# A change to a kernel

A Trainium2 kernel in raw Bass for eight cores. Each change is traced through the code before it is run; then its result is given, and at the end why.

## The inputs

From the reference program:

~~~python
D_MODEL = 1024
BATCH = 8
SEQ = 2048
DEPTH = 2
DEC_BATCH = 128
DEC_SEQ = 8
PAST_LEN = 16384
PAGE_SIZE = 128
H_A = 4
DV_A = D_MODEL // 2 // H_A
DK_A = DV_A // 2
GLA_LOWRANK = 16
GLA_TAU = 16.0
H_B = 4
DV_B = D_MODEL // 2 // H_B
DK_B = 128
H_C = 4
DK_C = D_MODEL // H_C
DV_C = 2 * DK_C
D_FF = ((8 * D_MODEL // 3 + 127) // 128) * 128
CHUNK = 64
ROPE_BASE = 10000.0
EPS = 1e-6
N_EVEN = (DEPTH + 1) // 2
N_ODD = DEPTH // 2
EVEN_SPLITS = (H_A * DK_A, H_A * DK_A, H_A * DV_A, H_A * DV_A, GLA_LOWRANK, H_B * DK_B, H_B * DK_B, H_B * DV_B, H_B * DV_B)
EVEN_IN = sum(EVEN_SPLITS)
ODD_SPLITS = (H_C * DK_C, H_C * DK_C, H_C * DV_C, H_C * DV_C)
ODD_IN = sum(ODD_SPLITS)
kernel_name = 'hybrid_gla_hgrn2_retnet_macaron_decode_step'
def setup_inputs(seed: int = 0) -> dict:
    key = jax.random.key(seed)
    ks = jax.random.split(key, 20)
    def nrm(k, shape, scale):
        return jax.random.normal(k, shape, jnp.float32) * scale
    return {
        'x_prompt': nrm(ks[0], (BATCH, SEQ, D_MODEL), 1.0),
        'x_sample': nrm(ks[1], (DEC_BATCH, DEC_SEQ, D_MODEL), 1.0),
        'state_gla': nrm(ks[2], (N_EVEN, DEC_BATCH, H_A, DK_A, DV_A), 0.5),
        'state_hgrn': nrm(ks[3], (N_EVEN, DEC_BATCH, H_B, DK_B, DV_B), 0.5),
        'state_ret': nrm(ks[4], (N_ODD, DEC_BATCH, H_C, DK_C, DV_C), 0.5),
        'norm_w': 1.0 + nrm(ks[5], (DEPTH, 6, D_MODEL), 0.05),
        'ffn_w_gate': nrm(ks[6], (DEPTH, 2, D_MODEL, D_FF), D_MODEL ** -0.5),
        'ffn_w_up': nrm(ks[7], (DEPTH, 2, D_MODEL, D_FF), D_MODEL ** -0.5),
        'ffn_w_down': nrm(ks[8], (DEPTH, 2, D_FF, D_MODEL), D_FF ** -0.5),
        'even_w_in': nrm(ks[9], (N_EVEN, D_MODEL, EVEN_IN), D_MODEL ** -0.5),
        'gla_w_gate2': nrm(ks[10], (N_EVEN, GLA_LOWRANK, H_A * DK_A), GLA_LOWRANK ** -0.5),
        'gla_b_gate': nrm(ks[11], (N_EVEN, H_A * DK_A), 0.1),
        'gla_norm_w': 1.0 + nrm(ks[12], (N_EVEN, DV_A), 0.05),
        'hgrn_lb_table': nrm(ks[13], (DEPTH + 1, H_B * DK_B), 0.5),
        'hgrn_norm_w': 1.0 + nrm(ks[14], (N_EVEN, DV_B), 0.05),
        'even_w_out': nrm(ks[15], (N_EVEN, H_A * DV_A + H_B * DV_B, D_MODEL), (H_A * DV_A + H_B * DV_B) ** -0.5),
        'odd_w_in': nrm(ks[16], (N_ODD, D_MODEL, ODD_IN), D_MODEL ** -0.5),
        'ret_norm_w': 1.0 + nrm(ks[17], (N_ODD, DV_C), 0.05),
        'odd_w_out': nrm(ks[18], (N_ODD, H_C * DV_C, D_MODEL), (H_C * DV_C) ** -0.5),
    }
~~~

## The kernel

This version passes the check below. Parts that the changes do not touch are left out, as marked.

~~~python
import numpy as np
import concourse.bass as bass
import concourse.mybir as mybir
from concourse.bass_utils import run_bass_kernel_spmd
F32, BF16 = mybir.dt.float32, mybir.dt.bfloat16
AF = mybir.ActivationFunctionType
ALU = mybir.AluOpType
D = 1024
NTOK = 2176
DFF = 2816
PAST = 16384
EPS = 1e-6
NCORE = 8
GAMMA = [1.0 - 2.0 ** (-5.0 - h) for h in range(4)]
BLOCKS = [[[0, 1, 16], [2, 3, 4]], [[5, 6, 7], [8, 9, 10]], [[11, 12, 13], [14, 15]]]
NB = 384
SAMPLE = 16
NWS = 10
NWD = 8
NE = 6
LAG = 7
NS0 = 3
def block_of(g, t):
    return 0 if t in BLOCKS[g][0] else 1
def cols_of(g, t):
    i = BLOCKS[g][block_of(g, t)].index(t)
    return slice(i * 128, (i + 1) * 128)
def width(g, b):
    return 128 * len(BLOCKS[g][b])
def late_width(g, b):
    return width(g, b) + 128 * (((g, b) == (2, 1)) - ((g, b) == (0, 0)))
def width_at(g, b, l, late):
    return late_width(g, b) if l and late else width(g, b)
def attn_tiles(g, b):
    return sorted(BLOCKS[g][b], key=lambda t: (t != SAMPLE, t))
def tiles_of(g):
    return BLOCKS[g][0] + BLOCKS[g][1]
def norm_before(g, l, i):
    if i > 0:
        return (g, l, i - 1)
    return (g, 0, 5) if l else None
def summed(g, l, i):
    return i in (1, 5)
def weave(mains, steps):
    steps = list(steps)
    for m in mains:
        yield m
        if steps:
            yield from steps.pop(0)
    for s in steps:
        yield from s
MAINS = ("er", "ev", "eqb", "eq", "ek", "eg", "ox", "og", "ov")
def make_order():
    order = []
    add = order.append
    def squares(g, l, i, b, kc):
        return ("sq", g, l, i, b, kc)
    def apply(g, l, i, b, kcs):
        return [("ap", g, l, i, b, kc) for kc in kcs]
    def pre_norm(g, l, i, b):
        return [[("st", g, l, i, b)], apply(g, l, i, b, range(4)), apply(g, l, i, b, range(4, 8))]
    def norms(g, l, i, b):
        steps = [[("st", g, l, i, b)]]
        if (l, i) == (1, 5):
            steps += [apply(g, l, i, b, range(4)), apply(g, l, i, b, range(4, 8)) + [("yout", g, b)]]
            if g < 2:
                steps += [[("xin", g + 1, b)], [squares(g + 1, 0, 0, b, kc) for kc in range(8)]] + pre_norm(g + 1, 0, 0, b)
            return steps
        nxt = (g, 1, 0) if i == 5 else (g, l, i + 1)
        for k0 in range(0, 8, 2):
            steps.append([x for kc in (k0, k0 + 1) for x in (("ap", g, l, i, b, kc), squares(*nxt, b, kc))])
        return steps + pre_norm(*nxt, b)
    def ffn(g, l, f, steps, lag=LAG):
        def gu(j, b):
            return ("gu", g, l, f, j, b)
        def dn(m, b):
            units = [("dn", g, l, f, m, b), squares(g, l, 4 * f + 1, b, m)]
            return units + [("xpre", g + 1, b)] if (l, f, m) == (1, 1, 7) and g < 2 else units
        order.extend(weave([gu(j, 0) for j in range(lag)], steps))
        for j in range(lag, 22):
            order.extend([gu(j, 0), gu(j - lag, 1)])
        for m in range(8):
            order.extend(dn(m, 0))
            if m < lag:
                add(gu(22 - lag + m, 1))
        chain = norms(g, l, 4 * f + 1, 0)
        for m in range(8):
            order.extend(dn(m, 1))
            if chain:
                order.extend(chain.pop(0))
        for c in chain:
            order.extend(c)
        return norms(g, l, 4 * f + 1, 1)
    def outproj(g, l, steps=()):
        order.extend(x for y in weave([[("op", g, l, m, 0), squares(g, l, 3, 0, m)] for m in range(8)], [[s] for s in steps]) for x in y)
        chain = norms(g, l, 3, 0)
        for m in range(8):
            order.extend([("op", g, l, m, 1), squares(g, l, 3, 1, m)])
            if chain:
                order.extend(chain.pop(0))
        for c in chain:
            order.extend(c)
        return norms(g, l, 3, 1)
    def gla_proj(g, b):
        tiles = BLOCKS[g][b]
        values = [[("ev", g, 0, t)] for t in tiles]
        values[-2].append(("eg", g, 0, 0, b))
        values[-1].append(("eg", g, 0, 1, b))
        gates = [[("er", g, h, b)] for h in range(4)]
        gates[0].append(("et", g, 0, 0, b))
        gates[1].append(("et", g, 0, 1, b))
        return [[("elr", g, b)]] + values + gates + [[(k, g, c, b)] for c in range(2) for k in ("eq", "ek")]
    def hgrn_proj(g, b):
        mains = [[("eg", g, 1, c, b)] for c in range(4)] + [[("ev", g, 1, t)] for t in BLOCKS[g][b]]
        mains += [[("eqb", g, c, b)] for c in range(4)] + [[("er", g, h, b)] for h in range(4, 8)]
        for c in range(4):
            mains[c + 1].append(("ef", g, c, b))
            mains[c + 2].append(("et", g, 1, c, b))
            mains[c + 3].append(("ey", g, c, b))
            mains[max(c + 4, len(mains) - 6 + c)].append(("em", g, c, b))
        return mains
    def even_attn(g, mx, b):
        steps = []
        tiles = attn_tiles(g, b)
        for n, t in enumerate(tiles):
            steps.append([("ea", g, mx, t)])
            steps.append([("eb", g, mx, t)] + ([("ez", g, mx, t)] if t < SAMPLE else []))
            if n and tiles[n - 1] < SAMPLE:
                steps[-2].append(("ec", g, mx, tiles[n - 1]))
        steps.append([("ec", g, mx, tiles[-1])])
        if g == 2 and b == 1:
            steps[-1].append(("estore", g, mx))
        return steps
    def with_states(g, l, seq):
# ... lines 135 to 138 left out
        for j in range(16):
            units += [[("os", g, p, j, 0)] + ([("on", g, p, j + 1)] if j < 15 else []), [("os", g, p, j, 1)]]
        mains = sum(1 for u in seq if u[0] in MAINS) - 3
        out, n, done = [], 0, 0
# ... lines 143 to 170 left out
    def even(g, steps):
        before, seq = steps, []
        for b in range(2):
            for mx, proj in enumerate((gla_proj, hgrn_proj)):
                seq.extend(x for y in weave(proj(g, b), [[c] for c in before]) for x in y)
                before = even_attn(g, mx, b)
        order.extend(with_states(g, 0, seq) if g else with_even_states(seq))
        return before
    def odd_proj(g, h, b):
        mains = ([[("ox", g, h, w, v, b)] for w in range(2) for v in range(2)]
                 + [[("ov", g, h, t)] for t in BLOCKS[g][b]] + [[("og", g, h, d, b)] for d in range(4)])
        mains[2].insert(0, ("orot", g, h, 0, b))
        mains[5].insert(0, ("orot", g, h, 1, b))
        return mains
# ... lines 185 to 203 left out
        before, seq = steps, []
# ... lines 205 to 218 left out
    order.extend(squares(0, 0, 0, 0, kc) for kc in range(8))
# ... lines 220 to 259 left out
def wd_of(u):
    return ("dn",) + u[1:5] if u[0] == "dn" else None
class Plan:
    RINGS = {"A": (0, 1), "B": (2, 3), "C": (4, 5), "F": (0, 1, 2)}
    @staticmethod
    def rings(u):
        if u[0] == "gu":
            return "AB"
        if u[0] == "dn":
            return "C"
        if u[0] in ("er", "elr", "eg", "eqb", "eq", "ek", "ev", "og", "ox", "ov", "op"):
            return "F"
        return ""
    def __init__(self):
        self.order = make_order()
        self.ws, self.ws_end = [], {}
        self.ws_place, self.bank = {}, {}
        turn = {r: 0 for r in self.RINGS}
        for u in self.order:
            for c in ws_of(u):
                if c not in self.ws_place:
# ... lines 281 to 287 left out
class Sig:
    def __init__(self, nc, name, known, step):
        self.sem, self.known, self.step, self.n, self.at = nc.alloc_semaphore(name), known, step, 0, {}
    def tick(self, key):
        self.n += self.step
        self.at[key] = self.n
        return self.sem, self.step
    def value(self, key):
        return self.known[key] if self.known is not None else self.step
class Eng:
    def __init__(self, e):
        self.e, self.seen = e, {}
    def wait_ge(self, sig, key):
        v = sig.value(key)
        if self.seen.get(sig, 0) < v:
            self.seen[sig] = v
            self.e.wait_ge(sig.sem, v)
def _consts():
# ... lines 306 to 308 left out
    pos = np.concatenate([np.arange(2048), np.tile(PAST + np.arange(8), 16)]).astype(np.float32)
# ... lines 310 to 341 left out
CONST_SHAPES = dict(ident=[128, 128], ones=[128, 128], rope=[128, 2, NTOK], mask0=[128, 2, 128],
                    scanm=[128, 2, NB], epsr=[3, 4, 2, 128], dmt=[128, 4, 2, 128], dkc=[128, 4, 2], bm=[128, 16],
                    hm=[128, 2])
IN_SHAPES = dict(
# ... lines 346 to 350 left out
OUT_SHAPES = dict(yT=[D, NTOK], gla_p=[4, 64, 128], hgrn_p=[4, 128, 128], ret_p=[4, 256, 512],
                  gla_s=[16, 4, 64, 128], hgrn_s=[16, 4, 128, 128], ret_s=[16, 4, 256, 512])
def build(known=None):
    nc = bass.Bass("TRN2", target_bir_lowering=False)
    P = Plan()
    dr = {}
    for k, shp in IN_SHAPES.items():
        dr[k] = nc.dram_tensor(k, shp, F32, kind="ExternalInput").ap()
    for k, shp in CONST_SHAPES.items():
        dr[k] = nc.dram_tensor("c_" + k, shp, F32, kind="ExternalInput").ap()
    for k, shp in OUT_SHAPES.items():
        dr[k] = nc.dram_tensor(k, shp, F32, kind="ExternalOutput").ap()
    scr_ret = nc.dram_tensor("scr_ret", [4, 256, 512], F32, kind="Internal").ap()
    pk_x = nc.dram_tensor("pk_x", [128, 8, 128], F32, kind="Internal").ap()
    pk_q = nc.dram_tensor("pk_q", [4, 128, 2, 128], BF16, kind="Internal").ap()
    pk_v = nc.dram_tensor("pk_v", [4, 128, 512], BF16, kind="Internal").ap()
    pk_k = nc.dram_tensor("pk_k", [4, 128, 256], BF16, kind="Internal").ap()
    pk_g = nc.dram_tensor("pk_g", [4, 128, 4, 128], BF16, kind="Internal").ap()
    pk_o = nc.dram_tensor("pk_o", [4, 128, 512], F32, kind="Internal").ap()
    pk_h = nc.dram_tensor("pk_h", [2, 128, 4, 128], BF16, kind="Internal").ap()
    def sb(name, shape, dt):
        return nc.alloc_sbuf_tensor(name, shape, dt)
    X = [sb("X%d" % b, [128, 8, NB], F32) for b in range(2)]
    XN = [sb("XN%d" % b, [128, 8, NB], BF16) for b in range(2)]
    HB = [sb("HB%d" % b, [128, 22, NB], BF16) for b in range(2)]
    YB = [sb("YB%d" % b, [128, 8, NB], F32) for b in range(2)]
    flat = [y[:, :, :].rearrange("p a n -> p (a n)") for y in YB]
    FB, FG, TQ = ([flat[0][:, i * NB:(i + 1) * NB] for i in r] for r in ((0, 1), (2, 3), (4, 5, 6, 7)))
    FG.append(flat[1][:, 1024:1024 + NB])
    XH = [x[:, 0:16, :].rearrange("p a n -> p (a n)").bitcast(F32).rearrange("p (a n) -> p a n", a=8) for x in HB]
    ZE = [flat[1][:, i * 512:(i + 1) * 512] for i in range(2)]
    WDR = sb("WDR", [128, NWD * 22 * 128], BF16)
    WD = [WDR[:, i * 2816:(i + 1) * 2816].rearrange("p (a n) -> p a n", a=22) for i in range(NWD)]
    QE = [WDR[:, i * 1536:(i + 1) * 1536].rearrange("p (a n) -> p a n", a=4) for i in (0, 1)]
    KE = [WDR[:, i * 1536:(i + 1) * 1536].rearrange("p (a n) -> p a n", a=4) for i in (2, 3)]
    VE = [WDR[:, i * 1536:(i + 1) * 1536].rearrange("p (a n) -> p a n", a=3) for i in (4, 5)]
    KT = [WDR[:, i * 1536:(i + 1) * 1536].rearrange("p (a n) -> p a n", a=3) for i in (6, 7)]
    SE = WDR[:, 13824:14848].bitcast(F32).rearrange("p (a n) -> p a n", a=4)
    TK = [WDR[:, 12288 + i * 768:12288 + (i + 1) * 768].bitcast(F32) for i in range(2)]
    SSQ = WDR[:, 15360:15616].rearrange("p (a n) -> p a n", a=2)
    SSV, SSK = WDR[:, 15616:16128], WDR[:, 16128:16384]
    S0F = [WDR[:, 16384 + i * 2048:18432 + i * 2048].bitcast(F32).rearrange("p (a n) -> p a n", a=2) for i in range(NS0)]
    E0F = [S0F[i // 2][:, i % 2, :] for i in range(NE)]
    ROPE = [WDR[:, b * 1536:(b + 1) * 1536].bitcast(F32).rearrange("p (a n) -> p a n", a=2) for b in range(2)]
    QK = [WDR[:, 3072 + b * 1536:4608 + b * 1536].rearrange("p (a n) -> p a n", a=4) for b in range(2)]
    VR = [WDR[:, 6144 + b * 1536:7680 + b * 1536].rearrange("p (a n) -> p a n", a=3) for b in range(2)]
    SR = [WDR[:, 9216 + i * 2048:11264 + i * 2048].bitcast(F32).rearrange("p (a n) -> p a n", a=2) for i in range(2)]
    SRB = [WDR[:, 13312 + i * 1024:14336 + i * 1024].rearrange("p (a n) -> p a n", a=2) for i in range(2)]
    QKF = flat[0][:, 0:4 * NB].rearrange("p (a n) -> p a n", a=4)
    QKC = flat[0][:, 4 * NB:6 * NB].rearrange("p (a n) -> p a n", a=2)
    QKS = flat[0][:, 6 * NB:8 * NB].rearrange("p (a n) -> p a n", a=2)
    ZR = [flat[1][:, b * 4 * NB:(b + 1) * 4 * NB].rearrange("p (a n) -> p a n", a=4) for b in range(2)]
    spare = [x[:, 16:22, :].rearrange("p a n -> p (a n)") for x in HB]
    SQ, VX = spare[0][:, 0:512], [spare[0][:, 512 + 512 * i:1024 + 512 * i] for i in range(2)]
    KX = [spare[0][:, 512 + 256 * i:768 + 256 * i] for i in range(2)]
    GS = spare[0][:, 1024:1536].rearrange("p (a n) -> p a n", a=4)
    KR = spare[0][:, 1536:2304].rearrange("p (a n) -> p a n", a=3)
    S0B = [spare[1][:, 1024 * i:1024 * i + 1024].rearrange("p (a n) -> p a n", a=2) for i in range(2)]
    LR = [spare[0][0:16, 1536 + NB * b:1536 + NB * (b + 1)] for b in range(2)]
    RS = [sb("RS%d" % b, [128, NB], F32) for b in range(2)]
    TMP = [sb("TMP%d" % i, [128, NB], F32) for i in range(2)]
    SGR = sb("SGR", [128, 2 * NB], F32)
    SGT = [SGR[:, i * NB:(i + 1) * NB] for i in range(2)]
    OS = SGR[:, 0:512]
    PT = [sb("PT%d" % i, [128, 512], BF16) for i in range(2)]
    RTN = sb("RTN", [128, 1024], F32)
    RT = [RTN[:, 0:512], RTN[:, 512:1024]]
    ACC = [RTN[:, b * NB:(b + 1) * NB] for b in range(2)]
    SQF = [[x[:, 1 + 2 * i:3 + 2 * i, :].rearrange("p a n -> p (a n)").bitcast(F32) for i in range(2)] for x in XN]
    RTR = [RTN[:, b * NB:(b + 1) * NB] for b in range(2)]
    BC = [sb("BC%d" % i, [128, 3, 4], F32) for i in range(2)]
    EL = [sb("EL%d" % i, [128, 4, 16], F32) for i in range(2)]
    NOML = sb("NOML", [128, 4], F32)
    RTS = sb("RTS", [128, 128], F32)
    ST = [sb("SA", [128, 2, 128], F32), sb("SB", [128, 4, 128], F32)]
    STB = [[sb("SAb%d" % i, [128, 2, 128], BF16) for i in range(2)], [sb("SBb%d" % i, [128, 4, 128], BF16) for i in range(2)]]
    WSR = sb("WSR", [128, 2 * NWS, 8, 128], BF16)
    WS = [WSR[:, 2 * i:2 * i + 2, :, :] for i in range(NWS)]
    IDENT = sb("IDENT", [128, 128], BF16)
    ONES = sb("ONES", [128, 128], BF16)
    MASK0 = sb("MASK0", [128, 2, 128], F32)
    SCANM = sb("SCANM", [128, 2, NB], BF16)
    EPSR = sb("EPSR", [3, 4, 2, 128], BF16)
    DMT = [SGR[:, 512:768].rearrange("p (a n) -> p a n", a=2), sb("DMT1", [128, 2, 128], F32)]
    DKC = sb("DKC", [128, 4, 2], F32)
    BM = sb("BM", [128, 16], F32)
    HM = sb("HM", [128, 2], F32)
    NW = sb("NW", [128, 96], F32)
    NWH = sb("NWH", [128, 96], F32)
    W2 = sb("W2", [16, 256], BF16)
    NBG = sb("NBG", [128, 2], F32)
    GLANW = sb("GLANW", [128, 1], F32)
    HGNW = sb("HGNW", [128, 1], F32)
    RETNW = sb("RETNW", [128, 4], F32)
    LBT = sb("LBT", [128, 3, 4], F32)
    LB = sb("LB", [128, 4], F32)
    OML = sb("OML", [128, 4], F32)
    EX = [[sb("EX%d%d" % (i, b), [128, 4, 3, 4], F32) for b in range(2)] for i in range(2)]
    PS = [nc.alloc_psum_tensor("PS%d" % i, [128, 512], F32) for i in range(7)]
    PSN = 6
    PS7 = nc.alloc_psum_tensor("PS7", [128, 512], F32)
    PST, PSS = PS7[:, 0:256].bitcast(BF16), PS7[:, 256:512]
    sigs = {}
    def sig(name, step=1):
        sigs[name] = Sig(nc, name, known.get(name) if known else None, step)
        return sigs[name]
# ... lines 457 to 462 left out
    d_wd = [sig("d_wd%d" % i, 16) for i in range(NWD)]
    d_rope = [sig("d_rope%d" % b, 16) for b in range(2)]
    d_dq = [sig("d_dq%d" % i, 16) for i in range(2)]
    d_s0 = [sig("d_s0%d" % i, 16) for i in range(NS0)]
    d_e0 = [sig("d_e0%d" % i, 16) for i in range(NE)]
    d_e0o = [sig("d_e0o%d" % i, 16) for i in range(NE)]
    d_s0o = [sig("d_s0o%d" % i, 16) for i in range(NS0)]
    d_srld = [sig("d_srld%d" % i, 16) for i in range(2)]
    d_srst = [sig("d_srst%d" % i, 16) for i in range(2)]
    d_stout = sig("d_stout", 16)
# ... lines 473 to 487 left out
    def nwi(l, i, kc):
        return (l * 6 + i) * 8 + kc
    def qk_ready(g, mx, b):
        return (prd, ("ek", g, 1, b)) if mx == 0 else (emd, ("em", g, 3, b))
    def prompt_tiles(g, b):
        return sum(1 for t in BLOCKS[g][b] if t < SAMPLE)
    def block_done(E, g, mx, b):
        if b or g:
            g2, b2 = (g, 0) if b else (g - 1, 1)
            E.wait_ge(outm, ("eb", g2, mx, attn_tiles(g2, b2)[-1]))
            if SAMPLE in BLOCKS[g2][b2]:
                E.wait_ge(s0k, ("es", g2, mx, 15))
    def state_src(mx, j):
        if mx == 0:
            return dr["sgla"][j].rearrange("(c u) d v -> (u d) c v", u=2)
        return dr["shg"][j].rearrange("h d v -> d h v")
    def earlier_tile(g, t, n):
        tiles = [x for x in tiles_of(g) if x < SAMPLE]
        i = tiles.index(t) - n
        return tiles[i] if i >= 0 else None
    def last_tile(g, b):
        return BLOCKS[g][b][-1]
    def last_ret(g, b):
        return [t for t in BLOCKS[g][b] if t < SAMPLE][-1]
    def last_prompt(g):
        return [t for t in tiles_of(g) if t < SAMPLE][-1]
    def tensor_program(engine):
        E = Eng(engine)
        mm = engine.matmul
        emptied = {}
        def take(bank, by, key):
            if bank in emptied:
                E.wait_ge(*emptied[bank])
            emptied[bank] = (by, key)
            return PS[bank] if bank < 7 else PS7
        def weights_here(u):
            slots = []
            for c in ws_of(u):
                s = P.ws_place[c]
                E.wait_ge(d_ws[s], c)
                slots.append(WS[s])
            return slots
        def normed(g, l, i, b):
            E.wait_ge(apl, ("ap", g, l, i, b, 7))
        E.wait_ge(d_constp, "w2")
        E.wait_ge(c_dve, "masks")
        for u in P.order:
            k, g = u[0], u[1]
            if k == "st":
# ... lines 537 to 563 left out
            elif k == "dn":
# ... lines 565 to 568 left out
                for j in range(22):
                    E.wait_ge(hid, ("gu", g, l, f, j, b))
                    ins = mm(py[:, 0:n], WD[m][:, j, :], HB[b][:, j, 0:n], start=j == 0, stop=j == 21)
                ins.then_inc(*dnm.tick(u))
            elif k == "op":
# ... lines 574 to 577 left out
                for kc in range(nkc):
# ... lines 579 to 581 left out
                    elif l and kc % 4 == 0:
                        E.wait_ge(ogr, ("od", g, kc // 4, b))
                        if g == 2 and b == 1:
                            E.wait_ge(*((d_hs, kc // 4) if kc < 8 else (ogr, ("sf", g, kc // 4, 1))))
                    ins = mm(py[:, 0:n], w[:, kc // 8 if l else m % 2, kc % 8, :], HB[b][:, kc, 0:n], start=kc == 0, stop=kc == nkc - 1)
                ins.then_inc(*dnm.tick(u))
            elif k in ("er", "elr", "eqb", "eq", "ek", "og", "ox") or (k == "eg" and u[2] == 1):
# ... lines 589 to 605 left out
            elif k in ("ev", "ov"):
# ... lines 607 to 609 left out
                weights_here(u)
                s0, s1 = (P.ws_place[c] for c in ws_of(u))
                ps = take(P.bank[u, "F"], pra, u)
                for kc in range(8):
# ... lines 614 to 751 left out
    def scalar_program(engine):
        E = Eng(engine)
        act = engine.activation
        for u in P.order:
# ... lines 756 to 816 left out
            elif k == "er":
                _, g, h, b = u
                n = width(g, b)
                E.wait_ge(prm, u)
                act(out=HB[b][:, h, 0:n], in_=PS[P.bank[u, "F"]][:, 0:n], func=AF.Silu).then_inc(*pra.tick(u))
            elif k == "elr":
                b = u[2]
# ... lines 824 to 890 left out
            elif k == "en":
                _, g, mx, j = u
                n = 256 if mx == 0 else 512
                E.wait_ge(d_e0[j % NE], u)
                if j >= 2:
                    E.wait_ge(s0m, ("es", g, mx, j - 2))
                act(out=S0B[j % 2][:, 0, 0:n], in_=E0F[j % NE][:, 0:n], func=AF.Copy).then_inc(*s0c.tick(u))
            elif k == "ob" and u[3] == SAMPLE:
                _, g, h, t = u
# ... lines 900 to 903 left out
            elif k == "sf" and u[3] == 0:
                _, g, p, i = u
                E.wait_ge(osd, ("os", g, p, 15, 0))
                if out_before.get(u):
                    E.wait_ge(osm, out_before[u])
# ... lines 909 to 938 left out
            elif k == "ec":
                R = RT[ec_place[u]]
# ... lines 941 to 946 left out
            elif k == "og":
                _, g, h, d, b = u
                n = width(g, b)
                E.wait_ge(prm, u)
                act(out=HB[b][:, h * 4 + d, 0:n], in_=PS[P.bank[u, "F"]][:, 0:n], func=AF.Silu).then_inc(*pra.tick(u))
            elif k == "ox":
                _, g, h, w, v, b = u
# ... lines 954 to 975 left out
                act(out=SRB[srb_place[u]][:, :, :], in_=SR[h % 2][:, :, :], func=AF.Copy).then_inc(*srb.tick(u))
            elif k == "on":
                _, g, p, j = u
                s = j % NS0
                E.wait_ge(d_s0[s], ("os", g, p, j, 0))
                before = ("os", g, p, j - 2, 0) if j >= 2 else None
                if before:
                    E.wait_ge(s0m, before)
                act(out=S0B[j % 2][:, :, :], in_=S0F[s][:, :, :], func=AF.Copy).then_inc(*s0c.tick(u))
    def vector_program(engine):
        E = Eng(engine)
        tt, ts, stt, copy = engine.tensor_tensor, engine.tensor_scalar, engine.scalar_tensor_tensor, engine.tensor_copy
        def mul(out, a, b2):
            return tt(out=out, in0=a, in1=b2, op=ALU.mult)
        def plus(out, a, b2):
            return tt(out=out, in0=a, in1=b2, op=ALU.add)
# ... lines 992 to 1012 left out
        for u in P.order:
            k, g = u[0], u[1]
            if k == "ap":
# ... lines 1016 to 1023 left out
                else:
                    w = NW if i == 3 else NWH
                    T = TMP[tmp % 2]
# ... lines 1027 to 1031 left out
            elif k == "gu":
# ... lines 1033 to 1037 left out
                    E.wait_ge(d_pg, 3)
                if u == ("gu", 0, 1, 1, 0, 0):
                    E.wait_ge(d_pk, 3)
                if u[:1] + u[3:] == ("gu", 1, 0, 0) and g == 1:
                    E.wait_ge(d_ph, l)
                mul(HB[b][:, j, 0:n], SGT[P.bank[u, "A"]][:, 0:n], PS[P.bank[u, "B"]][:, 0:n]).then_inc(*hid.tick(u))
                if u == ("gu", 0, 0, 0, 2, 1):
                    bounds()
# ... lines 1046 to 1140 left out
            elif k == "ez":
# ... lines 1142 to 1149 left out
                z = ZE[ez_place[u]].rearrange("p (a n) -> p a n", a=4)
                stt(out=z, in0=src, scalar=w[:, 0:1], in1=HB[b][:, mx * 4:mx * 4 + 4, cs], op0=ALU.mult, op1=ALU.mult).then_inc(*ozd.tick(u))
            elif k == "en":
                _, g, mx, j = u
# ... lines 1154 to 1158 left out
            elif k == "es":
# ... lines 1160 to 1168 left out
                for h in range(4):
                    c, pr = (h // 2, slice(h % 2 * 64, h % 2 * 64 + 64)) if mx == 0 else (h, slice(0, 128))
                    src = ps[pr, c * 256 + h % 2 * 128:c * 256 + h % 2 * 128 + 128] if mx == 0 else ps[:, h * 128:(h + 1) * 128]
                    v = slice(c * 128, (c + 1) * 128)
                    ins = stt(out=E0F[j % NE][pr, v], in0=src, scalar=EL[mx][pr, c, j:j + 1], in1=E0F[j % NE][pr, v], op0=ALU.mult, op1=ALU.add)
                ins.then_inc(*s0u.tick(u))
            elif k == "orot":
# ... lines 1176 to 1203 left out
            elif k == "oq":
# ... lines 1205 to 1211 left out
                for d in range(4):
                    ins = stt(out=ZR[b][:, d, cs], in0=src[:, d * 128:(d + 1) * 128], scalar=RETNW[:, d:d + 1], in1=HB[b][:, h * 4 + d, cs], op0=ALU.mult, op1=ALU.mult)
                ins.then_inc(*ozd.tick(u))
            elif k == "ob" and u[3] < SAMPLE:
# ... lines 1216 to 1231 left out
            elif k == "on":
                _, g, p, j = u
                E.wait_ge(d_ss, p)
                if j >= 2:
                    E.wait_ge(s0k, ("os", g, p, j - 2, 1))
                ts(out=KX[j % 2][:, :], in0=SSK[:, :], scalar1=BM[:, j:j + 1], scalar2=None, op0=ALU.mult).then_inc(*s0v.tick(u))
            elif k == "os":
                _, g, p, j, v = u
                s = j % NS0
                if v == 0:
                    E.wait_ge(s0m, u)
                    o = OS[:, :].rearrange("p (d n) -> p d n", d=4)[:, :, j * 8:j * 8 + 8]
                    plus(o, o, PSS[:, 0:32].rearrange("p (d n) -> p d n", d=4)).then_inc(*osd.tick(u))
                E.wait_ge(s0c, ("on", g, p, j))
                E.wait_ge(s0k, u)
                stt(out=S0F[s][:, v, :], in0=S0F[s][:, v, :], scalar=float(GAMMA[p] ** 8), in1=PS[4 + v * (p % 2)][:, :], op0=ALU.mult, op1=ALU.add).then_inc(*s0u.tick(u))
            elif k == "sf" and u[3] == 0:
                _, g, p, i = u
# ... lines 1250 to 1254 left out
    def gpsimd_program(engine):
        E = Eng(engine)
# ... lines 1257 to 1262 left out
        def load(n):
            c, s = P.ws[n], n % NWS
            if c[0] == "gu":
                _, g, l, f, j = c
                dma(out=WS[s][:, :, :, :], in_=dr["wgu"][l, f, j]).then_inc(*d_ws[s].tick(c))
            elif c[0] == "elr":
                dma(out=WS[s][:, 0, :, 0:16], in_=dr["elr"]).then_inc(*d_ws[s].tick(c))
            elif c[0] == "oo":
                dma(out=WS[s][:, :, :, :], in_=dr["owout"][c[2]].rearrange("p (a k) n -> p a k n", a=2)).then_inc(*d_ws[s].tick(c))
            else:
                w, c0 = ("ewin", c[2]) if c[0] == "e" else ("owin", c[2]) if c[0] == "o" else ("ewout", 2 * c[2])
                dma(out=WS[s][:, :, :, :], in_=dr[w][c0:c0 + 2].rearrange("a p k n -> p a k n")).then_inc(*d_ws[s].tick(c))
# ... lines 1275 to 1285 left out
        for u in P.order:
# ... lines 1287 to 1319 left out
            if u[0] == "en":
# ... lines 1321 to 1323 left out
                E.wait_ge(tbl, ("et", g, mx, nch - 1, 0))
                st = E0F[j % NE][:, 0:nch * 128].rearrange("p (c v) -> p c v", c=nch)
                engine.tensor_tensor(out=st, in0=st, in1=EL[mx][:, 0:nch, j:j + 1].broadcast_to([128, nch, 128]), op=ALU.mult).then_inc(*s0e.tick(u))
            if u[0] == "ec":
# ... lines 1328 to 1331 left out
                r, z = (x.rearrange("p (a n) -> p a n", a=4) for x in (RT[ec_place[u]], ZE[ez_place[("ez",) + u[1:]]]))
                engine.tensor_tensor(out=HB[b][:, mx * 4:mx * 4 + 4, cs], in0=z, in1=r, op=ALU.mult).then_inc(*ogt.tick(u))
            if u[0] == "od":
                _, g, h, b = u
# ... lines 1336 to 1338 left out
                for d in range(4):
                    ins = engine.tensor_tensor(out=HB[b][:, 4 * h + d, 0:n], in0=ZR[b][:, d, 0:n], in1=RTR[b][:, 0:n], op=ALU.mult)
                ins.then_inc(*ogr.tick(u))
            if u[0] == "sf" and u[3] == 1:
                _, g, p, i = u
                E.wait_ge(ors, u)
                E.wait_ge(ozd, ("sf", g, p, 0))
                for d in range(4):
                    out = GS[:, d, :] if g == 1 else HB[1][:, 4 * p + d, 256:384]
                    ins = engine.tensor_tensor(out=out, in0=OS[:, d * 128:(d + 1) * 128], in1=RTS[:, :], op=ALU.mult)
                ins.then_inc(*ogr.tick(u))
            first = u[:4] == ("gu", 0, 0, 0)
            entry = 4 if u[0] == "gu" and u[2:4] == (0, 0) else 0
            if u[0] == "gu" and u[5] == 0 and (0 <= u[4] - entry < NWD if not first else u[4] >= 6 and u[4] % 2 == 0):
                _, g, l, f, m, b = u
                m = m // 2 - 3 if first else m - entry
                if f:
# ... lines 1356 to 1360 left out
                        for h in (2, 3) if g < 2 else (3,):
                            E.wait_ge(d_srst[h % 2] if g < 2 else d_stout, (g, h, 1))
                    if g or l == 0:
                        out, n = (d_s0o, NS0) if g else (d_e0o, NE)
                        for s in range(n):
                            j = max(j for j in range(16) if j % n == s)
                            E.wait_ge(out[s], ("os", g, 2 * g - 2 + l, j, 1) if g else ("es", g, 1, j))
                    else:
                        E.wait_ge(d_pq, 3)
# ... lines 1370 to 1374 left out
    def sync_program(engine):
        E = Eng(engine)
# ... lines 1377 to 1380 left out
        def constants():
            for name, dst in (("mask0", MASK0), ("dkc", DKC), ("bm", BM), ("hm", HM), ("bg", NBG),
                              ("glanw", GLANW), ("hgnw", HGNW), ("retnw", RETNW), ("lbt", LBT)):
                dma(out=dst[tuple(slice(None) for _ in dst.shape)], in_=dr[name]).then_inc(*d_const.tick(name))
        def load_state(u):
            k, g, h, j = u[:4]
            s = j % NS0
            if k == "en":
                e = j % NE
                if h or j >= NE:
                    E.wait_ge(d_e0o[e], ("es", g, h, j - NE) if j >= NE else ("es", g, 0, max(i for i in range(16) if i % NE == e)))
                E.wait_ge(dnm, ("dn", g, 0, 0, 7, 1))
                n, nc2 = (256, 2) if h == 0 else (512, 4)
                dma(out=E0F[e][:, 0:n].rearrange("p (c v) -> p c v", c=nc2), in_=state_src(h, j)).then_inc(*d_e0[e].tick(u))
            else:
                before = s0_before.get(u)
                if before:
                    E.wait_ge(d_s0o[s], before)
                E.wait_ge(dnm, ("dn", g, h % 2, 0, 7, 1))
                dma(out=S0F[s][:, :, :], in_=dr["sret"][j, h].rearrange("(c p) v -> p c v", p=128)).then_inc(*d_s0[s].tick(u))
        def spans(g, b):
            n, c0 = 128 * prompt_tiles(g, b), BLOCKS[g][b][0] * 128
            yield slice(0, n), slice(c0, c0 + n)
            if last_tile(g, b) == SAMPLE:
                yield slice(n, n + 128), slice(2048, 2176)
        for u in P.order:
# ... lines 1407 to 1434 left out
            elif k == "orope":
                if g == 2:
                    E.wait_ge(d_ph, 1)
                    for p in range(2):
                        dma(out=HB[1][:, 4 * p:4 * p + 4, 256:384], in_=pk_h[p]).then_inc(*d_hs.tick(p))
                for b in range(2):
                    E.wait_ge(dnm, ("dn", g, 1, 0, 7, 1))
# ... lines 1442 to 1446 left out
            elif k == "park":
# ... lines 1448 to 1455 left out
                E.wait_ge(pra, ("og", g, h, 3, 0))
                dma(out=pk_g[h], in_=HB[0][:, 4 * h:4 * h + 4, 256:384]).then_inc(*d_pg.tick(h))
                E.wait_ge(scp, ("oa", g, h, SAMPLE))
                dma(out=pk_k[h], in_=KR[:, 2, :]).then_inc(*d_pk.tick(h))
                E.wait_ge(pra, ("ob", g, h, SAMPLE))
                dma(out=pk_o[h], in_=OS[:, :]).then_inc(*d_po.tick(h))
            elif k == "sload":
# ... lines 1463 to 1469 left out
                    E.wait_ge(ogr, ("sf", (p + 1) // 2, p - 1, 1))
                for dst, src in ((SSQ, pk_q[p]), (SSV, pk_v[p]), (SSK, pk_k[p]), (GS, pk_g[p]), (OS[:, :], pk_o[p])):
                    dma(out=dst, in_=src).then_inc(*d_ss.tick(p))
                for j in range(2):
                    load_state(("os", g, p, j, 0))
            elif k == "sf" and g == 1 and u[3] == 1:
                E.wait_ge(ogr, u)
# ... lines 1477 to 1502 left out
            elif k == "eload":
                for j in range(NE):
                    load_state(("en", 0, u[2], j))
            elif k == "es":
                _, g, h, j = u
                n, nc2, dst = (256, 2, dr["gla_s"][j].rearrange("(c u) d v -> (u d) c v", u=2)) if h == 0 else (512, 4, dr["hgrn_s"][j].rearrange("h d v -> d h v"))
                E.wait_ge(s0u, u)
                dma(out=dst, in_=E0F[j % NE][:, 0:n].rearrange("p (c v) -> p c v", c=nc2)).then_inc(*d_e0o[j % NE].tick(u))
                if 2 <= j < 18 - NE:
                    load_state(("en", g, h, j + NE - 2))
            elif k == "os":
                _, g, h, j, v = u
                s = j % NS0
                if v == 0:
                    if j + 2 < 16:
                        load_state(("os", g, h, j + 2, 0))
                else:
                    E.wait_ge(s0u, u)
                    dma(out=dr["ret_s"][j, h].rearrange("(c p) v -> p c v", p=128), in_=S0F[s][:, :, :]).then_inc(*d_s0o[s].tick(u))
            elif k == "estore":
                E.wait_ge(std, ("eb", g, u[2], last_prompt(g)))
# ... lines 1524 to 1526 left out
                    dma(out=dr["hgrn_p"].rearrange("h d v -> d h v"), in_=ST[1][:, :, :]).then_inc(*d_stout.tick("hgrn"))
        for b in range(2):
            E.wait_ge(d_y[b], (2, b))
        for s in range(NS0):
            E.wait_ge(d_s0o[s], [x for x in P.order if x[0] == "os" and x[3] % NS0 == s][-1])
        E.wait_ge(d_stout, (2, 3, 1))
    sgt_before, pt_before, out_before, bc_before, state_before, s0_before, rot_before, kr_before, ec_before = {}, {}, {}, {}, {}, {}, {}, {}, {}
    eg_before, ef_before, et_before, tq_before, tk_before, k1_before, se_before, ez_before = {}, {}, {}, {}, {}, {}, {}, {}
    ez_place, ec_place, acc_before = {}, {}, {}
    srb_place, srb_read, srb_before, copies = {}, {}, {}, []
    seen = {}
    def follow(table, ring, u, key):
        if ring in seen:
            table[u] = seen[ring]
        seen[ring] = key
    for u in P.order:
        if u[0] == "sq" and u[5] == 1 and summed(*u[1:4]):
            follow(acc_before, ("acc", u[4]), u, u[:5] + (5,))
        if u[0] == "gu":
            follow(sgt_before, ("sgt", P.bank[u, "A"]), u, u)
        elif u[0] in ("ea", "oa"):
            follow(pt_before, ("pt", u[3] % 2), u, ("eb" if u[0] == "ea" else "ob",) + u[1:])
            if u[0] == "oa":
                i = BLOCKS[u[1]][block_of(u[1], u[3])].index(u[3])
                follow(kr_before, ("kr", i), u, (outm, ("ob",) + u[1:]) if u[3] < SAMPLE else (d_pk, u[2]))
        elif u[0] in ("ez", "oq") or (u[0] == "sf" and u[3] == 0):
            follow(out_before, "out", u, u[:3] + (1,) if u[0] == "sf" else ({"ez": "ec", "oq": "oc"}[u[0]],) + u[1:])
            if u[0] == "ez":
                ez_place[u] = len(ez_place) % 2
                follow(ez_before, ("ez", ez_place[u]), u, ("ec",) + u[1:])
        elif u[0] == "ec":
            ec_place[u] = len(ec_place) % 2
            follow(ec_before, ("ec", ec_place[u]), u, u)
        elif u[0] == "eg":
            follow(eg_before, ("eg", u[3] % 3), u, u)
        elif u[0] == "ef":
            follow(k1_before, ("k1", u[2] % 2), u, u)
            follow(tq_before, ("tq", u[2]), u, None)
            if seen.get(("fb", u[2] % 2)):
                ef_before[u] = seen["fb", u[2] % 2]
        elif u[0] == "et":
            mx, c = u[2], u[3]
            if mx == 0:
                follow(tq_before, ("tq", c), u, None)
                follow(et_before, ("fb", c % 2), u, u)
            else:
                seen["fb", c % 2] = u
            follow(tk_before, ("tk", c % 2), u, (prd, ("ek", u[1], c, u[4])) if mx == 0 else (ekd, ("ey", u[1], c, u[4])))
            seen["tq", c] = (prd, ("eq", u[1], c, u[4])) if mx == 0 else (emd, ("em", u[1], c, u[4]))
        if u[0] == "olc" or (u[0] == "oy" and u[3] < last_prompt(u[1])):
# ... lines 1577 to 1581 left out
        elif u[0] == "eb" and u[3] < SAMPLE:
            follow(state_before, ("state", u[2]), u, u)
            if u[3] > 0:
                follow(se_before, "se", u, u)
        elif u[0] == "orot":
            follow(rot_before, "rot", u, u)
        elif u[0] == "os" and u[4] == 0:
            follow(s0_before, ("s0", u[3] % NS0), u, u[:4] + (1,))
    for c in copies:
        srb_read[("ob", c[1], c[2], tiles_of(c[1])[0] if c[0] == "olc" else c[3] + 1)] = srb_place[c]
    with nc.Block() as block:
        @block.tensor
        def _(e):
            tensor_program(e)
        @block.scalar
        def _(e):
            scalar_program(e)
        @block.vector
        def _(e):
            vector_program(e)
        @block.gpsimd
        def _(e):
            gpsimd_program(e)
        @block.sync
        def _(e):
            sync_program(e)
    return nc, {n: s.at for n, s in sigs.items()}
_NC_CACHE = {}
def _get_nc():
    if 0 not in _NC_CACHE:
        _, known = build()
        _NC_CACHE[0], _ = build(known)
    return _NC_CACHE[0]
# ... lines 1615 to 1666 left out
def kernel(**inputs):
    nc = _get_nc()
    maps = make_in_maps(**inputs)
    res = run_bass_kernel_spmd(nc, maps, core_ids=list(range(NCORE)))
    return assemble(res.results)
~~~

## The check

Each version is built for the chip and then run in the instruction-level simulator with its race detector on. The run must end, and the outputs must be finite and agree with the reference within bounds. A version can fail by a data race, a semaphore race, a deadlock, NaN or inf, wrong values, a read of memory that it has not written, or a refusal by the build. The simulator fills memory that was never written with NaN and refuses most reads of bytes that still belong to an earlier tile.

## Change 1, to the kernel above

~~~diff
--- before.py
+++ after.py
@@ -19,7 +19,9 @@
 NWD = 8
 NE = 6
 LAG = 7
-NS0 = 3
+NS0 = (5, 3)
+def place_of(p, j):
+    return j % NS0[p % 2]
 def block_of(g, t):
     return 0 if t in BLOCKS[g][0] else 1
 def cols_of(g, t):
@@ -389,7 +391,7 @@
     TK = [WDR[:, 12288 + i * 768:12288 + (i + 1) * 768].bitcast(F32) for i in range(2)]
     SSQ = WDR[:, 15360:15616].rearrange("p (a n) -> p a n", a=2)
     SSV, SSK = WDR[:, 15616:16128], WDR[:, 16128:16384]
-    S0F = [WDR[:, 16384 + i * 2048:18432 + i * 2048].bitcast(F32).rearrange("p (a n) -> p a n", a=2) for i in range(NS0)]
+    S0F = [WDR[:, 16384 + i * 2048:18432 + i * 2048].bitcast(F32).rearrange("p (a n) -> p a n", a=2) for i in range(3)]
     E0F = [S0F[i // 2][:, i % 2, :] for i in range(NE)]
     ROPE = [WDR[:, b * 1536:(b + 1) * 1536].bitcast(F32).rearrange("p (a n) -> p a n", a=2) for b in range(2)]
     QK = [WDR[:, 3072 + b * 1536:4608 + b * 1536].rearrange("p (a n) -> p a n", a=4) for b in range(2)]
@@ -400,6 +402,7 @@
     QKC = flat[0][:, 4 * NB:6 * NB].rearrange("p (a n) -> p a n", a=2)
     QKS = flat[0][:, 6 * NB:8 * NB].rearrange("p (a n) -> p a n", a=2)
     ZR = [flat[1][:, b * 4 * NB:(b + 1) * 4 * NB].rearrange("p (a n) -> p a n", a=4) for b in range(2)]
+    S0F += [x[:, 8:14, :].rearrange("p a n -> p (a n)")[:, 0:2048].bitcast(F32).rearrange("p (a n) -> p a n", a=2) for x in HB]
     spare = [x[:, 16:22, :].rearrange("p a n -> p (a n)") for x in HB]
     SQ, VX = spare[0][:, 0:512], [spare[0][:, 512 + 512 * i:1024 + 512 * i] for i in range(2)]
     KX = [spare[0][:, 512 + 256 * i:768 + 256 * i] for i in range(2)]
@@ -463,10 +466,10 @@
     d_wd = [sig("d_wd%d" % i, 16) for i in range(NWD)]
     d_rope = [sig("d_rope%d" % b, 16) for b in range(2)]
     d_dq = [sig("d_dq%d" % i, 16) for i in range(2)]
-    d_s0 = [sig("d_s0%d" % i, 16) for i in range(NS0)]
+    d_s0 = [sig("d_s0%d" % i, 16) for i in range(5)]
     d_e0 = [sig("d_e0%d" % i, 16) for i in range(NE)]
     d_e0o = [sig("d_e0o%d" % i, 16) for i in range(NE)]
-    d_s0o = [sig("d_s0o%d" % i, 16) for i in range(NS0)]
+    d_s0o = [sig("d_s0o%d" % i, 16) for i in range(5)]
     d_srld = [sig("d_srld%d" % i, 16) for i in range(2)]
     d_srst = [sig("d_srst%d" % i, 16) for i in range(2)]
     d_stout = sig("d_stout", 16)
@@ -976,7 +979,7 @@
                 act(out=SRB[srb_place[u]][:, :, :], in_=SR[h % 2][:, :, :], func=AF.Copy).then_inc(*srb.tick(u))
             elif k == "on":
                 _, g, p, j = u
-                s = j % NS0
+                s = place_of(p, j)
                 E.wait_ge(d_s0[s], ("os", g, p, j, 0))
                 before = ("os", g, p, j - 2, 0) if j >= 2 else None
                 if before:
@@ -1038,6 +1041,8 @@
                     E.wait_ge(d_pg, 3)
                 if u == ("gu", 0, 1, 1, 0, 0):
                     E.wait_ge(d_pk, 3)
+                if g and (l, f, j) == (0, 1, 8):
+                    E.wait_ge(d_s0o[3 + b], ("os", g, 2 * g - 2, 13 + b, 1))
                 if u[:1] + u[3:] == ("gu", 1, 0, 0) and g == 1:
                     E.wait_ge(d_ph, l)
                 mul(HB[b][:, j, 0:n], SGT[P.bank[u, "A"]][:, 0:n], PS[P.bank[u, "B"]][:, 0:n]).then_inc(*hid.tick(u))
@@ -1237,7 +1242,7 @@
                 ts(out=KX[j % 2][:, :], in0=SSK[:, :], scalar1=BM[:, j:j + 1], scalar2=None, op0=ALU.mult).then_inc(*s0v.tick(u))
             elif k == "os":
                 _, g, p, j, v = u
-                s = j % NS0
+                s = place_of(p, j)
                 if v == 0:
                     E.wait_ge(s0m, u)
                     o = OS[:, :].rearrange("p (d n) -> p d n", d=4)[:, :, j * 8:j * 8 + 8]
@@ -1361,7 +1366,7 @@
                         for h in (2, 3) if g < 2 else (3,):
                             E.wait_ge(d_srst[h % 2] if g < 2 else d_stout, (g, h, 1))
                     if g or l == 0:
-                        out, n = (d_s0o, NS0) if g else (d_e0o, NE)
+                        out, n = (d_s0o, NS0[l]) if g else (d_e0o, NE)
                         for s in range(n):
                             j = max(j for j in range(16) if j % n == s)
                             E.wait_ge(out[s], ("os", g, 2 * g - 2 + l, j, 1) if g else ("es", g, 1, j))
@@ -1384,7 +1389,7 @@
                 dma(out=dst[tuple(slice(None) for _ in dst.shape)], in_=dr[name]).then_inc(*d_const.tick(name))
         def load_state(u):
             k, g, h, j = u[:4]
-            s = j % NS0
+            s = place_of(h, j)
             if k == "en":
                 e = j % NE
                 if h or j >= NE:
@@ -1470,7 +1475,7 @@
                     E.wait_ge(ogr, ("sf", (p + 1) // 2, p - 1, 1))
                 for dst, src in ((SSQ, pk_q[p]), (SSV, pk_v[p]), (SSK, pk_k[p]), (GS, pk_g[p]), (OS[:, :], pk_o[p])):
                     dma(out=dst, in_=src).then_inc(*d_ss.tick(p))
-                for j in range(2):
+                for j in range(2 if p % 2 else 3):
                     load_state(("os", g, p, j, 0))
             elif k == "sf" and g == 1 and u[3] == 1:
                 E.wait_ge(ogr, u)
@@ -1512,10 +1517,10 @@
                     load_state(("en", g, h, j + NE - 2))
             elif k == "os":
                 _, g, h, j, v = u
-                s = j % NS0
+                s, ahead = place_of(h, j), 2 if h % 2 else 3
                 if v == 0:
-                    if j + 2 < 16:
-                        load_state(("os", g, h, j + 2, 0))
+                    if j + ahead < 16:
+                        load_state(("os", g, h, j + ahead, 0))
                 else:
                     E.wait_ge(s0u, u)
                     dma(out=dr["ret_s"][j, h].rearrange("(c p) v -> p c v", p=128), in_=S0F[s][:, :, :]).then_inc(*d_s0o[s].tick(u))
@@ -1527,8 +1532,8 @@
                     dma(out=dr["hgrn_p"].rearrange("h d v -> d h v"), in_=ST[1][:, :, :]).then_inc(*d_stout.tick("hgrn"))
         for b in range(2):
             E.wait_ge(d_y[b], (2, b))
-        for s in range(NS0):
-            E.wait_ge(d_s0o[s], [x for x in P.order if x[0] == "os" and x[3] % NS0 == s][-1])
+        for s in range(5):
+            E.wait_ge(d_s0o[s], [x for x in P.order if x[0] == "os" and place_of(x[2], x[3]) == s][-1])
         E.wait_ge(d_stout, (2, 3, 1))
     sgt_before, pt_before, out_before, bc_before, state_before, s0_before, rot_before, kr_before, ec_before = {}, {}, {}, {}, {}, {}, {}, {}, {}
     eg_before, ef_before, et_before, tq_before, tk_before, k1_before, se_before, ez_before = {}, {}, {}, {}, {}, {}, {}, {}
@@ -1586,7 +1591,7 @@
         elif u[0] == "orot":
             follow(rot_before, "rot", u, u)
         elif u[0] == "os" and u[4] == 0:
-            follow(s0_before, ("s0", u[3] % NS0), u, u[:4] + (1,))
+            follow(s0_before, ("s0", place_of(u[2], u[3])), u, u[:4] + (1,))
     for c in copies:
         srb_read[("ob", c[1], c[2], tiles_of(c[1])[0] if c[0] == "olc" else c[3] + 1)] = srb_place[c]
     with nc.Block() as block:
~~~

### Trace

1. The diff, hunk by hunk.
   - `NS0` becomes `(5, 3)`, and `place_of(p, j)` gives `j % 5` for even p and `j % 3` for odd p.
   - The base `S0F` list keeps three places in WDR.
   - `S0F +=` adds two places, `x[:, 8:14, :]` cut to 2048 bf16: place 3 in HB[0], place 4 in HB[1].
   - `d_s0` and `d_s0o` grow to five semaphores each.
   - Scalar `on` and vector `os` use `place_of`.
   - Vector `gu` at (l, f, j) = (0, 1, 8), g > 0, gains a wait on `d_s0o[3 + b]`, key j = 13 + b.
   - The gpsimd wait before WD loads uses `NS0[l]`.
   - `load_state` uses `place_of`; `sload` preloads three states for even p; sync `os` loads `j + 3` for even p.
   - The final sync waits cover five places, and `s0_before` is keyed by `place_of`.

2. Shapes. Rows 8:14 hold 6 * 384 = 2304 bf16, of which 2048 are kept. Bitcast, they are 1024 F32, viewed as `[128, 2, 512]`, the same as the WDR places. Flat elements 0:2048 cover rows 8 to 12 whole and 128 columns of row 13. DMA, ScalarE and VectorE operands in SBUF are legal here. No allocation is added.

3. Does lookahead 3 overwrite a state in use? For p = 0, preload fills places 0, 1, 2. `os` j = 0 loads j = 3 into place 3; j = 1 loads 4 into place 4; j = 2 loads 5 into place 0, with `s0_before` = os j = 0, v = 1. Its store was issued earlier on sync, so the wait can be met. Middle trip: j = 7 loads 10 into place 0, after the store of j = 5. Last: j = 12 loads 15 into place 0, after the store of 10. Each load that reuses a place waits for a full store increment, and that store waited for `s0u`. The ring is sound.

4. Does the change from 5 to 3 places between p = 0 and p = 1 confuse the keys? The last users for p = 0 are place 0: j = 15, 1: 11, 2: 12, 3: 13, 4: 14. For p = 1, j = 0, 1, 2 follow 15, 11, 12 by `s0_before`. Before that, WD loads overwrite WDR, and gpsimd waits on `out[s]` for s in 0..4 with exactly j = 15, 11, 12, 13, 14. For l = 1, n = 3 gives 15, 13, 14, which matches `j % 3`. Those keys exist on those semaphores.

5. Who else touches HB rows 8 to 13 at the start? The loads wait for `dn` (g, 0, 0, 7, 1), the last matmul of FFN 0, so its HB reads are complete. XH covers rows 0:16, but `xpre` for group g follows the last `dn` of g - 1 in its block, and `gu` of (g, 0, 0) comes between. In the even layer `er` writes rows `h` = 0..7, `ec` writes `mx * 4` to `mx * 4 + 4`, and the output projection of l = 0 reads `kc` of an 8-row contraction. Scratch is in rows 16:22. These do not overlap.

6. Does the next FFN overwrite an unstored state? `gu` (g, 0, 1, 8, 0) waits for store 13 on `d_s0o[3]`, and `gu` (g, 0, 1, 8, 1) for store 14 on `d_s0o[4]`. Rows 0..7 lie outside the places, rows 9 up are written later on the same vector stream. These are the last users, p = 2g - 2. Closed.

7. What about writers of HB other than `gu`, `er` and `ec`? Gpsimd has, for `sf` i = 1:
   `out = GS[:, d, :] if g == 1 else HB[1][:, 4 * p + d, 256:384]`.
   For g = 1 the target is GS, in spare rows of HB[0]. For g = 2, p = 2 the target is HB[1] rows 8, 9, 10, 11, columns 256:384. In the flat view from row 8 these are elements 256:384, 640:768, 1024:1152, 1408:1536, all below 2048. They lie inside S0F[4].

8. When does `sf` (2, 2) run? The placing lines in `with_states` are left out, but printed lines bound it. It reads `OS = SGR[:, 0:512]`, after `osd` of ("os", 2, 2, 15, 0). `SGT` shares SGR, 0:384 and 384:768, and FFN 1 of layer 0 writes it. So `OS` must be consumed before that FFN, in the even layer. The result survives there since `width(2, 1)` is 256 and `gu` writes columns 0:256 only; the odd projection reads it later through `("sf", g, kc // 4, 1)` for kc 8..11. The new wait at `gu` j = 8 therefore comes too late for this writer.

9. Is place 4 idle by then? For p = 2 it holds j = 4, 9, 14. The last store is `dma(out=dr["ret_s"][14, 2]..., in_=S0F[4])`, issued by sync after `s0u` of ("os", 2, 2, 14, 1), incrementing `d_s0o[4]`. Gpsimd `sf` waits on `ors` u and on `ozd` of ("sf", 2, 2, 0). The vector order puts these after the last S0F update, so the stt is ordered. But the store's read is a DMA, and its completion semaphore, not the order of the compute, says that it has ended, by the Trainium skill's DMA page ("DMA: Bandwidth & Descriptors").

10. Does a chain carry `d_s0o[4]` into `sf`? The load of j = 15 goes to place 0 and waits for the store of 10. No p = 2 load reuses place 4 after 14. Printed waits on store 14 are at vector `gu` (2, 0, 1, 8, 1), gpsimd's WD loads for FFN 1 of that layer, and the end of sync. The first two belong to the later FFN and the last to kernel end. The scalar `sf` waits shown are `osd` and `osm`; the printed part has no store wait, and the old kernel had no reason for one, since S0F did not overlap HB. Store 14 reading rows 8 to 11 and the gpsimd multiply writing them are left unordered.

11. Are there other faults? `eload` and `en` still use `d_e0` and six halves of the WDR places. The final wait finds place 3 at j = 13 and place 4 at j = 14 of p = 2. All waits name earlier issued work, so no cycle appears.

12. Weighing. The ring, reloads and FFN reuse are closed. The remaining fault is place 4 in HB[1] against the `sf` output of p = 2 in group 2, four 128-column pieces, with store 14 not awaited. Values could come out right if the DMA is quick, but the two accesses have no order, so a race report is the expected first failure. The left-out placement and `sf` lines are the only uncertainty.

Verdict before the run: it fails with a data race (chance of passing: 9 in 100).

### Result

The version failed with a data race.

~~~text
RaceCondition: Single-core race (core 0)
WRITE(HB1) without proper synchronization with prior op READ(HB1) that updates d_s0o4 to 96, but this WRITE only waited on d_s0o4 >= 80. The prior op is SDMA packets on HWDGE queue of SP (qSPDynamicHW) engines 0,1,2,3,4,5,6,7,8,9,10,11,12,13,14,15 (#289 on engine 0).
Prior Instruction I-39541 :  SP DMACopy out=[dt.float32@ret_s_set+7602176:[[512, 128], [65536, 2], [1, 512]]] in=[dt.float32@HB1_set+1536:[[4224, 128], [512, 2], [1, 512]]] queue=qSPDynamicHW mode=Copy oob_is_err=True cce_op=AluOpType.bypass single_packet=False ant_dge_precooked=True  update:S[d_s0o4]+=16
Current Instruction I-38638 :  PL TensorTensor out=[dt.bfloat16@HB1_set+3328:[[8448, 128], [1, 128]]] in=[dt.float32@SGR_set:[[768, 128], [1, 128]], dt.float32@RTS_set:[[128, 128], [1, 128]]] op=AluOpType.mult 
~~~

## Trying a fix

Steps 7, 9 and 10 found this fault. Offset 3328 in rows of 384 is row 8, column 256, so the writer is `sf` (2, 2) at d = 0. Its wait covers 80, the store of j = 9; 96 is the store of j = 14. The gpsimd `sf` branch must wait for that store itself.

~~~diff
--- before.py
+++ after.py
@@ -1348,4 +1348,6 @@
                 _, g, p, i = u
                 E.wait_ge(ors, u)
+                if g == 2 and p == 2:
+                    E.wait_ge(d_s0o[4], ("os", g, p, 14, 1))
                 E.wait_ge(ozd, ("sf", g, p, 0))
                 for d in range(4):
~~~

The wait for 96 puts the end of the last place 4 read before all four multiplies. Sync issues that store at `os` (2, 2, 14, 1), ahead of `sf`, and it needs only `s0u`, so no cycle is visible. The `sf` of p = 3 touches row 12, but the same gpsimd stream has waited by then. HB[0] has no such writer. The remaining risk is a left-out writer of rows 8 to 13 that the first report hid. Chance of passing: 87 in 100.

The patched version passed the check.

The run confirms that waiting for count 96 removes the report, and the check found no other fault behind it; the patched version was not run on a chip. The wait did not have to stand in the gpsimd branch itself: a wait for the same store on the vector engine ahead of its `ozd` increment at ("sf", 2, 2, 0), which gpsimd awaits, would order the multiplies too. The patch cures the fault. It holds the gpsimd stream at `sf` (2, 2), later gpsimd work included, until store 14 has ended, and keeps all five places and the deeper lookahead. "HB[0] has no such writer" rests partly on left-out lines. The printed code shows no other place to mend.

## Why change 1 failed

The rule is that a compute write over bytes which a DMA of the sync queue reads must be ordered after that DMA's completion, by its own wait or through a chain of waits, and not only after the compute that filled them. In the kernel before the change all places of `S0F` lay in WDR, so the same `sf` write into HB[1] met no store.

A chip could be harmed (not run): the Trainium skill's page "DMA: Bandwidth & Descriptors" says that only the full semaphore count shows the transfer has ended, so `ret_s` could receive overwritten bytes.

The trace in hindsight. The forecast of the trace was right. Step 7 decided it by placing the `sf` output inside place 4, and steps 9 and 10 by finding no printed wait for store 14 ahead of it.

Steps 8 to 10 leaned on left-out placement and on left-out `sf` lines. The report settles the doubt that an unseen wait might carry store 14 to the gpsimd write.

To carry over. When a staging buffer moves into rows of another tensor, list every writer of those rows on every engine, column slices at computed row indices included, and check that each compute write over the buffer's bytes that follows its use is ordered, directly or through a chain of waits, after the completion of every DMA that reads those bytes, not just after the compute that filled them.
